# A change to a kernel

A Trainium2 kernel in raw Bass. Each change is traced through the code before it is run; then its result is given, and at the end why.

## The inputs

From the reference program:

~~~python
D_MODEL = 1024
BATCH = 1
SEQ = 256
DEPTH = 2
GRID_W = 64
CTX_LEN = 256
HEADS_A = 4
HD_A = 64
VD_A = 2 * HD_A
WIDTH_A = HEADS_A * VD_A
HEADS_B = 4
KV_HEADS_B = 2
REP_B = HEADS_B // KV_HEADS_B
HD_B = 64
WIDTH_B = HEADS_B * HD_B
WINDOW = 128
BLOCK = 128
CONV_CH = 256
CONV_K = 31
MIX_WIDTH = WIDTH_A + WIDTH_B + CONV_CH
SEG_QA = HEADS_A * 2 * HD_A
SEG_KA = HEADS_A * 2 * HD_A
SEG_VA = HEADS_A * VD_A
SEG_QB = HEADS_B * HD_B
SEG_KB = KV_HEADS_B * HD_B
SEG_VB = KV_HEADS_B * HD_B
SEG_UC = 2 * CONV_CH
IN_WIDTH = SEG_QA + SEG_KA + SEG_VA + SEG_QB + SEG_KB + SEG_VB + SEG_UC
SPLIT_POINTS = (SEG_QA,
                SEG_QA + SEG_KA,
                SEG_QA + SEG_KA + SEG_VA,
                SEG_QA + SEG_KA + SEG_VA + SEG_QB,
                SEG_QA + SEG_KA + SEG_VA + SEG_QB + SEG_KB,
                SEG_QA + SEG_KA + SEG_VA + SEG_QB + SEG_KB + SEG_VB)
N_EXPERTS = 16
N_GROUPS = 4
EXPERTS_PER_GROUP = N_EXPERTS // N_GROUPS
TOP_K = 2
def setup_inputs(seed: int = 0) -> dict:
    key = jax.random.key(seed)
    ks = jax.random.split(key, 24)
    D = D_MODEL
    def nrm(k, shape, s):
        return jax.random.normal(k, shape, jnp.float32) * s
    return {
        'x': nrm(ks[0], (BATCH, SEQ, D), 1.0),
        'c': nrm(ks[1], (BATCH, D), 1.0),
        'ctx': nrm(ks[2], (BATCH, CTX_LEN, D), 1.0),
        'c_ctx': nrm(ks[3], (D,), 1.0),
        'w_ada': nrm(ks[4], (DEPTH, D, 6 * D), 0.5 * D ** -0.5),
        'b_ada': nrm(ks[5], (DEPTH, 6 * D), 0.02),
        'g_mix': 1.0 + nrm(ks[6], (DEPTH, D), 0.05),
        'w_in': nrm(ks[7], (DEPTH, D, IN_WIDTH), D ** -0.5),
        'diff_lambda': nrm(ks[8], (DEPTH, 4, HD_A), 0.1),
        'diff_norm_g': 1.0 + nrm(ks[9], (DEPTH, VD_A), 0.05),
        'attn_sink': nrm(ks[10], (DEPTH, HEADS_B), 0.5),
        'conv_w': nrm(ks[11], (DEPTH, CONV_K, CONV_CH), CONV_K ** -0.5),
        'conv_b': nrm(ks[12], (DEPTH, CONV_CH), 0.02),
        'conv_ln_g': 1.0 + nrm(ks[13], (DEPTH, CONV_CH), 0.05),
        'conv_ln_b': nrm(ks[14], (DEPTH, CONV_CH), 0.02),
        'w_out': nrm(ks[15], (DEPTH, MIX_WIDTH, D), MIX_WIDTH ** -0.5),
        'g_ffn': 1.0 + nrm(ks[16], (DEPTH, D), 0.05),
        'router_w': nrm(ks[17], (D, N_EXPERTS), D ** -0.5),
        'router_bias': nrm(ks[18], (N_EXPERTS,), 0.01),
        'w1': nrm(ks[19], (DEPTH, N_EXPERTS, D, EXPERT_FF), D ** -0.5),
        'w3': nrm(ks[20], (DEPTH, N_EXPERTS, D, EXPERT_FF), D ** -0.5),
        'w2': nrm(ks[21], (DEPTH, N_EXPERTS, EXPERT_FF, D), EXPERT_FF ** -0.5),
        'g_final': 1.0 + nrm(ks[22], (D,), 0.05),
    }
def setup_inputs(seed=0):
    import zlib
    import numpy as np
    out = dict(_drawn_inputs(seed))
    spreads = {}
    factors = {'diff_lambda': 2.881,
     'attn_sink': 25.563,
     'conv_b': 6.345,
     'conv_ln_g': 3.389,
     'conv_ln_b': 8.0,
     'diff_norm_g': 3.422}
    for name, (base, spread) in spreads.items():
        noise = np.random.default_rng([zlib.crc32(name.encode()), seed]).standard_normal(out[name].shape)
        drawn = base * np.exp(spread * noise) if base else spread * noise
        out[name] = jnp.asarray(drawn.astype(out[name].dtype))
    for name, factor in factors.items():
        out[name] = (out[name] * factor).astype(out[name].dtype)
    return out
~~~

## The kernel

This version passes the check below. Parts that the changes do not touch are left out, as marked.

~~~python
import math
from contextlib import ExitStack
import concourse.bass as bass
import numpy as np
from concourse import mybir
P = 128
D = 1024
KD = D // P
S_LAT = 256
S_CTX = 256
TOK = S_LAT + S_CTX
TILES = TOK // P
DEPTH = 2
GRID_W = 64
HD = 64
BLK_A, BLK_B = 4, 2
BLK = BLK_A + BLK_B
VW = 512 + 128
CH = 256
KCONV = 31
PADC = KCONV // 2
E_N, E_G, E_F = 16, 4, 512
SLOT = 64
JMAX = TOK // SLOT
EPS = 1e-6
BIG = 1e30
NO_ROW = 1 << 20
WINDOW = 128
CHUNK = 512
ADA_N = 6 * D // CHUNK
IN_N = 5
OUT_N = D // CHUNK
UNITS = ADA_N + IN_N + OUT_N + 3 * E_N
RING = 6
C_ID, C_TRI, C_ONE = 0, 128, 256
C_ROPE = 384
C_MASK = C_ROPE + 2 * 128
C_I16 = C_MASK + 2 * 256
C_I4 = C_I16 + 16
C_TOK = C_I4 + 4
C_W = C_TOK + TILES
def routed(l):
    return TOK if l < DEPTH - 1 else S_LAT
def lambda_init(l):
    return 0.8 - 0.6 * math.exp(-0.3 * l)
# ... lines 46 to 68 left out
    def put(key, banks=range(8), bank=None):
        if bank is None:
            name = tuple(banks)
            bank = name[turn.get(name, 0) % len(name)]
            turn[name] = turn.get(name, 0) + 1
        plan[key] = (bank, uses[bank])
        uses[bank] += 1
# ... lines 76 to 118 left out
def in_jobs(l):
    q_tiles = TILES if l == 0 else 2
    return ([("uc", f) for f in (2, 3, 0, 1)] + [("ka", t) for t in range(TILES)] + [("b", t) for t in range(TILES)]
            + [("va", t) for t in range(TILES)] + [("qa", t) for t in range(q_tiles)])
def units_of(l):
    return [(i, u) for i in range(TILES if l == 0 else 2) for u in range(BLK)]
def t_jobs(l):
    return [(n, m) for n, (_, u) in enumerate(units_of(l)) for m in range(1 if u < BLK_A else 2)]
# ... lines 127 to 139 left out
def hybrid_moe_kernel(nc, A):
    fp32, i32 = mybir.dt.float32, mybir.dt.int32
    ALU, ACT, AX = mybir.AluOpType, mybir.ActivationFunctionType, mybir.AxisListType
    PLAN, USES = bank_plan()
    ctx = ExitStack()
    with ctx:
        def sb(name, shape, dt=fp32):
            return ctx.enter_context(nc.sbuf_tensor(name, shape, dt))
        def sem(name):
            return ctx.enter_context(nc.semaphore(name))
        def sems(name, n):
            return [sem(f"{name}_{k}") for k in range(n)]
        ring = sb("ring", [P, RING, KD, CHUNK])
        X = sb("X", [P, TILES, D])
        HT = sb("HT", [P, KD, TOK])
        gate = sb("gate", [P, 2, D])
        cst = sb("cst", [P, C_W])
        SC = sb("SC", [P, KD, 32])
        PC = sb("PC", [P, DEPTH, 15])
        NC = sb("NC", [P, DEPTH, 5])
        CW = sb("CW", [P, 2, DEPTH * KCONV])
# ... lines 161 to 165 left out
        AB = sb("AB", [P, 2, 2, KD])
        MCOL = sb("MCOL", [P, 2, 2, KD])
        half = sb("half", [P, 1])
# ... lines 169 to 180 left out
        AW = 2560 + 2 * 3072 + 1024 + 1144 + 1024 + 3840
        area = sb("area", [P, AW])
        at = [0]
        def cut(width, start=None):
            if start is not None:
                at[0] = start
            piece = area[:, at[0]:at[0] + width]
            at[0] += width
            assert at[0] <= AW, at[0]
            return piece
        V = cut(TILES * VW, 0).rearrange("p (t w) -> p t w", t=TILES)
        qT = cut(BLK * TOK).rearrange("p (b t) -> p b t", b=BLK)
        kT = cut(BLK * TOK).rearrange("p (b t) -> p b t", b=BLK)
        G = cut(2 * TOK).rearrange("p (c t) -> p c t", c=2)
        ZP_AT = at[0]
# ... lines 196 to 198 left out
        PB = cut(2048, S1).rearrange("p (b m k) -> p b m k", b=2, m=2)
        aT = cut(1024).rearrange("p (b k) -> p b k", b=2)
        O = [cut(BLK * P), area[:, ZP_AT:ZP_AT + BLK * P]]
        RT = cut(1024, S1).rearrange("p (b k) -> p b k", b=2)
        ST = cut(1024).rearrange("p (b k) -> p b k", b=2)
        bias12 = cut(1024).rearrange("p (b k) -> p b k", b=2)
        mst = cut(512)
        YS = cut(TILES * D, 0).rearrange("p (t d) -> p t d", t=TILES)
        bias0 = cut(512)
        mst0 = cut(512)
        PR = cut(128)
        CR = cut(128)
        CRS = cut(128)
        CWR = cut(256)
        DL = cut(DEPTH * 4 * HD).rearrange("p (l a d) -> p l a d", l=DEPTH, a=4)
        DLP = cut(DEPTH * 2 * HD).rearrange("p (l a d) -> p l a d", l=DEPTH, a=2)
        MR = cut(128)
        SI = cut(512).bitcast(i32)
        BC = cut(2 * 2 * D, 0).rearrange("p (c v d) -> p c v d", c=2, v=2)
        GF = cut(D)
# ... lines 219 to 221 left out
        R_AT = at[0]
        RW = 64
        def rt_tile(width):
            return cut(width)
        e_s, e_b, e_v, e_t, e_eq = (rt_tile(RW).rearrange("p (t e) -> p t e", e=E_N) for _ in range(5))
        oh = [rt_tile(RW).rearrange("p (t e) -> p t e", e=E_N) for _ in range(2)]
        MM = rt_tile(RW).rearrange("p (t e) -> p t e", e=E_N)
# ... lines 229 to 236 left out
        ROWI = rt_tile(2 * TILES).bitcast(i32).rearrange("p (k t) -> p k t", k=2)
# ... lines 238 to 242 left out
        TBi = TBf.bitcast(i32)
        DR = cut(4).bitcast(i32)
        gidx = cut(1).bitcast(i32)
        sidx = cut(1).bitcast(i32)
        xg = cut(D)
        YM_AT = at[0]
        xT = cut(KD * SLOT, 0).rearrange("p (k s) -> p k s", k=KD)
# ... lines 250 to 253 left out
        Y = cut(2 * TILES * D // 2, 0).rearrange("p (k b d) -> p k b d", k=2, b=2)
        GFIN = cut(D, 4096)
        ps = ctx.enter_context(nc.psum_tensor("ps", [P, 8, CHUNK], fp32))
        B_XT, B_GT, B_W13, B_W2 = 0, 1, 2, 3
        modD = nc.dram_tensor("mod_rows", [DEPTH, 2, 6 * D], fp32).ap()
        h2D = [nc.dram_tensor(f"h2_rows_{l}", [routed(l), D], fp32).ap() for l in range(DEPTH)]
        yD = [nc.dram_tensor(f"expert_rows_{l}", [2 * routed(l), D], fp32).ap() for l in range(DEPTH)]
        slotD = [nc.dram_tensor(f"slot_rows_{l}", [SLOT * E_N * JMAX, 4], i32).ap() for l in range(DEPTH)]
# ... lines 262 to 267 left out
        x_in = sem("x_in")
# ... lines 269 to 287 left out
        ln_v = sems("ln_variance", DEPTH)
        ln_r = sems("ln_rstd", DEPTH)
# ... lines 290 to 311 left out
        gath = sems("tokens_gathered", DEPTH)
        xt_full = sems("xT_product", DEPTH)
        xt_rdy = sems("xT_copied", DEPTH)
        gt_full = sems("gT_product", DEPTH)
        gt_rdy = sems("gT_copied", DEPTH)
        w13_full = sems("w13_product", DEPTH)
        si_rdy = sems("silu_made", DEPTH)
        g_rdy = sems("hidden_made", DEPTH)
        w2_full = sems("w2_product", DEPTH)
        y_rdy = sems("y_copied", DEPTH)
        scat = sems("y_scattered", DEPTH)
        y_in = sems("y_in", DEPTH)
        comb = sems("y_added", DEPTH)
        pe_passed = sem("pe_waits_passed")
        pool_passed = sem("pool_waits_passed")
        fin_ss = sem("final_squares")
        fin_rs = sem("final_rstd")
        fin_g = sem("final_gain_in")
        fin_o = sem("final_made")
        stored = sem("output_stored")
        def bank(key):
            return ps[:, PLAN[key][0], :]
        def claim(pe, key):
            b, u = PLAN[key]
            if u:
                pe.wait_ge(evict[b], u)
        def made(ins, key):
            ins.then_inc(full[PLAN[key][0]], 1)
        def wait_made(e, key):
            b, u = PLAN[key]
            e.wait_ge(full[b], u + 1)
        def taken(ins, key):
            ins.then_inc(evict[PLAN[key][0]], 1)
        def wait_taken(e, key):
            b, u = PLAN[key]
            e.wait_ge(evict[b], u + 1)
        def barrier(e, n):
            e.drain().then_inc(phase, 1)
            e.wait_ge(phase, 4 * n)
        def hold(e, semaphore, value, passed):
            e.wait_ge(semaphore, value)
            e.sem_inc(passed, 1)
        def bar(l, k):
            return 6 * l + k
# ... lines 356 to 358 left out
        U_ADA = [0, 1, 2, 3] + [4 + IN_N + k for k in range(8)]
        U_IN = {"uc": 4, "ka": 5, "b": 6, "va": 7, "qa": 8}
        IN_COL = {"qa": 0, "ka": 1, "va": 2, "b": 3, "uc": 4}
        U_OUT = 4 + IN_N + 8
        U_MOE = U_OUT + OUT_N
        def slot(l, n):
            return (UNITS * l + n) % RING
        def use(l, n):
            return (UNITS * l + n) // RING
        def arrived(e, l, n):
            e.wait_ge(ring_full[slot(l, n)], 16 * (use(l, n) + 1))
# ... lines 370 to 373 left out
        w2_v = A["w2"].rearrange("l e (k p) n -> l e p k n", p=P)
        block = ctx.enter_context(nc.Block())
        @block.sync
        def _(sp):
            def load(l, n, src):
                if use(l, n):
                    sp.wait_ge(ring_free[slot(l, n)], use(l, n))
                sp.dma_start(ring[:, slot(l, n)], src).then_inc(ring_full[slot(l, n)], 16)
            for l in range(DEPTH):
                order = sorted([(U_ADA[j], w_ada_v[l, :, :, j * CHUNK:(j + 1) * CHUNK]) for j in range(ADA_N)]
                               + [(U_IN[s], w_in_v[l, :, :, IN_COL[s] * CHUNK:(IN_COL[s] + 1) * CHUNK]) for s in U_IN]
                               + [(U_OUT + h, w_out_v[l, :, :, h * CHUNK:(h + 1) * CHUNK]) for h in range(OUT_N)],
                               key=lambda x: x[0])
                for n, src in order:
                    load(l, n, src)
                with sp.Fori(0, E_N // 2) as i:
                    for q in range(2):
                        e = 2 * i + q
                        for w in range(3):
                            n = U_MOE + 3 * q + w
                            sp.wait_ge(ring_free[slot(l, n)], i + use(l, n))
                            dst = ring[:, slot(l, n)]
                            if w < 2:
                                src = w13_v[w][l, bass.ds(e, 1)].squeeze(0)
                            else:
                                src = w2_v[l, bass.ds(e, 1)].squeeze(0)
                                dst = dst.rearrange("p k n -> p (k n)").rearrange("p (k n) -> p k n", k=4)
                            sp.dma_start(dst, src).then_inc(ring_full[slot(l, n)], 16)
        @block.gpsimd
        def _(pool):
            g = nc.gpsimd
            g.memset(half[:], -0.5)
            g.memset(SC[:], 0.0)
            sv = SI.rearrange("p (r w) -> p r w", w=4)
            g.memset(sv, 0)
            pool.drain()
            g.memset(sv[:, :, 1:2], NO_ROW)
            pool.drain().then_inc(setup, 1)
            pool.wait_ge(setup, 1)
            for l in range(DEPTH):
                pool.dma_start(slotD[l].rearrange("(p r) w -> p (r w)", p=SLOT), SI[0:SLOT, :]).then_inc(si_out, 16)
            def rsqrt(out, s_, m_, n):
                g.tensor_scalar(m_, s_, 1.0 / n, EPS, ALU.mult, ALU.add)
                pool.drain()
                return g.tensor_tensor(out, m_, half[:].to_broadcast(list(out.shape)), ALU.pow)
            for l in range(DEPTH):
                nq = TILES if l == 0 else 2
                conds = 2 if l == 0 else 1
                def load_bias(dst, q):
                    for j in range(4):
                        col = (4 * q + j) * CHUNK
                        pool.dma_start(dst[32 * j:32 * j + 32, :],
                                       A["b_ada"][l:l + 1, col:col + CHUNK].broadcast_to([32, CHUNK])).then_inc(bias_in[l], 16)
                def store_mod(src, q):
                    pool.wait_ge(mod_sb[l], q + 1)
                    for j in range(4):
                        col = (4 * q + j) * CHUNK
                        pool.dma_start(modD[l, :, col:col + CHUNK], src[32 * j:32 * j + 2, :]).then_inc(mod_out[l][q], 16)
                load_bias(bias0, 0)
                pool.wait_ge(ss_done[l], 1)
# ... lines 434 to 441 left out
                barrier(pool, bar(l, 1))
                g.memset(zpad[:, :, :, 0:PADC], 0.0)
                g.memset(zpad[:, :, :, PADC + S_LAT:], 0.0).then_inc(pads[l], 1)
                load_bias(bias12[:, 0], 1)
                load_bias(bias12[:, 1], 2)
                store_mod(mst, 1)
                pool.wait_ge(ln_v[l], 1)
                n_ln = TOK if l == 0 else S_LAT
                g.tensor_tensor(G[:, 1, 0:n_ln], G[:, 0, 0:n_ln], half[:].to_broadcast([P, n_ln]), ALU.pow).then_inc(ln_r[l], 1)
                store_mod(mst, 2)
                for q in (1, 2):
                    pool.wait_ge(mod_out[l][q], 64)
                barrier(pool, bar(l, 2))
                for cnd in range(conds):
                    pool.dma_start(gate[:, cnd], modD[l, cnd:cnd + 1, 2 * D:3 * D].broadcast_to([P, D])).then_inc(gate_in[l], 16)
# ... lines 457 to 468 left out
                for k in range(2):
                    for i in range(nq):
                        pool.indirect_dma_start(slotD[l], bass.IndirectOffsetOnAxis(ap=ROWI[:, k, i:i + 1], axis=0),
                                                PLi[:, k, i, :], None).then_inc(slot_out[l], 16)
                pool.wait_ge(slot_out[l], 16 * 2 * nq)
                pool.dma_start(TBi[0:SLOT, :], slotD[l].rearrange("(p r) w -> p (r w)", p=SLOT)).then_inc(tb_in[l], 16)
                barrier(pool, bar(l, 4))
                for cnd in range(conds):
                    pool.dma_start(gate[:, cnd], modD[l, cnd:cnd + 1, 5 * D:6 * D].broadcast_to([P, D])).then_inc(gate_in[l], 16)
                g.memset(DR[0:SLOT, :], NO_ROW)
                g.memset(ym[0:SLOT, :], 0.0)
                pool.drain().then_inc(init_m[l], 1)
                pool.wait_ge(tb_in[l], 16)
                pool.wait_ge(h2_out[l], 16 * nq)
                done = pool.alloc_register(f"pool_blocks_{l}")
                pool.reg_mov(done, 0)
                def scatter(b):
                    g.tensor_copy(sidx[0:SLOT, :], DR[0:SLOT, bass.ds((b + 2) % 4, 1)])
                    pool.drain()
                    pool.indirect_dma_start(yD[l], bass.IndirectOffsetOnAxis(ap=sidx[0:SLOT, :], axis=0), ym[0:SLOT, :], None,
                                            bounds_check=2 * routed(l) - 1, oob_is_err=False).then_inc(scat[l], 16)
                def step(col):
                    b = pool.snap(done)
                    hold(pool, xt_full[l], b + 1, pool_passed)
                    pool.reg_add(done, done, 1)
                    g.tensor_copy(gidx[0:SLOT, :], TBi[0:SLOT, bass.ds(4 * col, 1)])
                    g.tensor_copy(DR[0:SLOT, bass.ds(b % 4, 1)], TBi[0:SLOT, bass.ds(4 * col + 1, 1)])
                    pool.drain()
                    pool.indirect_dma_start(xg[0:SLOT, :], None, h2D[l], bass.IndirectOffsetOnAxis(ap=gidx[0:SLOT, :], axis=0)).then_inc(gath[l], 16)
                    hold(pool, y_rdy[l], b + 1, pool_passed)
                    scatter(b)
                with pool.Fori(0, E_N) as e:
                    blocks = pool.value_load(nb[0:1, bass.ds(e, 1)], min_val=0, max_val=JMAX)
                    step(e * JMAX)
                    with pool.If(blocks > 1):
                        with pool.Fori(1, blocks) as j:
                            step(e * JMAX + j)
                b = pool.snap(done)
                hold(pool, y_rdy[l], b + 1, pool_passed)
                scatter(b)
                hold(pool, y_rdy[l], b + 2, pool_passed)
                scatter(b + 1)
                hold(pool, scat[l], 16 * b + 32, pool_passed)
                barrier(pool, bar(l, 5))
                y_v = yD[l].rearrange("(k t p) d -> p k t d", k=2, p=P)
# ... lines 514 to 525 left out
        def _(act):
# ... lines 527 to 529 left out
            def par(dst, src):
                act.dma_start(dst, src).then_inc(par_in, 16)
# ... lines 532 to 537 left out
            par(CWR[0:DEPTH * KCONV, :], A["conv_w"].rearrange("l k c -> (l k) c"))
            par(DL.rearrange("p l a d -> p (l a d)"),
                A["diff_lambda"].rearrange("l a d -> (l a d)").rearrange("(o n) -> o n", o=1).broadcast_to([P, DEPTH * 4 * HD]))
            par(rw[:], A["router_w"].rearrange("(k p) e -> p k e", p=P))
            par(rb[:], A["router_bias"].rearrange("(o n) -> o n", o=1).broadcast_to([P, E_N]))
            par(sink[:].rearrange("p l h -> p (l h)"), A["attn_sink"].rearrange("l h -> (l h)").rearrange("(o n) -> o n", o=1).broadcast_to([P, DEPTH * 4]))
            act.dma_start(X[:, 0:2], A["x"].rearrange("b (t p) d -> p (b t) d", p=P)).then_inc(x_in, 16)
            act.dma_start(X[:, 2:4], A["ctx"].rearrange("b (t p) d -> p (b t) d", p=P)).then_inc(x_in, 16)
            act.wait_ge(par_in, 16 * N_PAR)
            s.activation(CRS[0:16, :], CR[0:16, :], ACT.Silu).then_inc(c_silu, 1)
            act.wait_ge(lam_sum, 1)
            s.activation(lamx[:], lamx[:], ACT.Exp).then_inc(lam_exp, 1)
            for l in range(DEPTH):
                nq = TILES if l == 0 else 2
                n_ln = TOK if l == 0 else S_LAT
                if l == 0:
                    act.wait_ge(x_in, 32)
                for t in range(TILES):
                    last = s.activation(YS[:, t], X[:, t], ACT.Square, accum_out=ss[:, t:t + 1])
# ... lines 557 to 568 left out
                def st_free(job):
                    k = staged.index(job)
                    if k >= 2:
                        wait_made(act, ("inT", l) + staged[k - 2])
                def copy_T(job):
                    seg, t = job
                    key = ("inT", l) + job
                    wait_made(act, key)
                    src = bank(key).rearrange("p (b t) -> p b t", b=4)
                    cols = slice(t * P, (t + 1) * P)
                    if seg == "b":
                        if t < 2 or l == 0:
                            s.activation(qT[:, 4:6, cols], src[:, 0:2], ACT.Identity)
                        last = s.activation(kT[:, 4:6, cols], src[:, 2:4], ACT.Identity)
                    else:
                        last = s.activation((qT if seg == "qa" else kT)[:, 0:4, cols], src, ACT.Identity)
                    taken(last, key)
                prev = None
                for job in in_jobs(l):
# ... lines 588 to 598 left out
                    elif seg in ("ka", "qa") and t >= 2:
                        wait_made(act, key)
                        st_free(job)
                        taken(s.activation(stg, bank(key), ACT.Identity), key)
                    elif seg == "b" and t >= 2:
                        wait_made(act, key)
                        st_free(job)
                        if l == 0:
                            s.activation(stg[:, 0:256], bank(key)[:, 0:256], ACT.Identity)
                        for a in range(2):
                            s.activation(stg[:, 256 + a * 64:].rearrange("p (j d) -> p j d", d=64)[:, 0::2],
                                         bank(key)[:, 256:384].rearrange("p (j d) -> p j d", d=64), ACT.Identity)
                        taken(s.activation(V[:, t, 512:640], bank(key)[:, 384:512], ACT.Identity), key)
                    if prev:
                        copy_T(prev)
                    prev = job if job in staged else None
                if prev:
                    copy_T(prev)
                act.wait_ge(ln_d[l], 1)
                s.activation(G[:, :, 0:n_ln], acc[:, :, 0:n_ln], ACT.Square).then_inc(ln_sq[l], 1)
                act.wait_ge(ln_n[l], 1)
                for c2 in range(2):
                    last = s.activation(G[:, c2, 0:n_ln], acc[:, c2, 0:n_ln], ACT.Exp, bias=NC[:, l, 2 + c2:3 + c2], scale=NC[:, l, c2:c2 + 1])
                last.then_inc(ln_e[l], 1)
                barrier(act, bar(l, 2))
                units, tj = units_of(l), t_jobs(l)
                def exps(n):
                    i, u = units[n]
                    kw = TOK if i < 2 else S_CTX
                    b = n % 2
                    act.wait_ge(nm_done[l], n + 1)
# ... lines 630 to 644 left out
                def copy_aT(k):
                    n, m = tj[k]
                    kw = TOK if units[n][0] < 2 else S_CTX
                    key = ("T", l, k)
                    wait_made(act, key)
                    if k >= 2:
                        wait_made(act, ("O", l, k - 2))
                    taken(s.activation(aT[:, k % 2, 0:kw], bank(key)[:, 0:kw], ACT.Identity), key)
                def mixed(i):
                    cols = slice(i * P, (i + 1) * P)
                    wait_made(act, ("MA", l, i))
                    taken(s.activation(HT[:, 0:4, cols], bank(("MA", l, i)).rearrange("p (b t) -> p b t", b=4), ACT.Identity,
                                       scale=NC[:, l, 4:5]), ("MA", l, i))
                    wait_made(act, ("MB", l, i))
                    taken(s.activation(HT[:, 4:6, cols], bank(("MB", l, i))[:, 0:256].rearrange("p (b t) -> p b t", b=2), ACT.Identity), ("MB", l, i))
# ... lines 660 to 667 left out
                def second(i):
                    act.wait_ge(x_add[l], i + 1)
                    s.activation(H2[:, i], X[:, i], ACT.Square, accum_out=ss[:, i:i + 1]).then_inc(ss2[l], 1)
                def route(i):
                    act.wait_ge(h2_done[l], i + 1)
                    act.dma_start(h2D[l].rearrange("(t p) d -> t p d", p=P)[i], H2[:, i]).then_inc(h2_out[l], 16)
                    for h in range(2):
                        key = ("h2T", l, i, h)
                        wait_made(act, key)
                        if i:
                            wait_made(act, ("rt", l, i - 1))
                        taken(s.activation(hTr[:, 4 * h:4 * h + 4], bank(key).rearrange("p (b t) -> p b t", b=4), ACT.Identity), key)
                    key = ("rt", l, i)
                    wait_made(act, key)
                    taken(s.activation(e_t[:, i], bank(key)[:, 0:E_N], ACT.Exp, scale=-1.0), key)
# ... lines 683 to 688 left out
                barrier(act, bar(l, 4))
                act.wait_ge(nb_ready[l], 1)
                done = act.alloc_register(f"act_blocks_{l}")
                act.reg_mov(done, 0)
                def step():
                    b = act.snap(done)
                    act.wait_ge(xt_full[l], b + 2)
                    s.activation(xT.rearrange("p k s -> p (k s)"), ps[:, B_XT, :], ACT.Identity).then_inc(xt_rdy[l], 1)
                    act.wait_ge(w13_full[l], b + 1)
                    s.activation(sg[0:SLOT, :], ps[0:SLOT, B_W13, :], ACT.Silu).then_inc(si_rdy[l], 1)
                    act.reg_add(done, done, 1)
                with act.Fori(0, E_N) as e:
                    blocks = act.value_load(nb[0:1, bass.ds(e, 1)], min_val=0, max_val=JMAX)
                    step()
                    with act.If(blocks > 1):
# ... lines 704 to 717 left out
        def _(dve):
# ... lines 719 to 740 left out
            for l in range(DEPTH):
# ... lines 742 to 745 left out
                def mod_rows(q, bias, dst):
                    key = ("ada", l, q)
                    wait_made(dve, key)
                    dve.wait_ge(bias_in[l], 64 * (1 if q == 0 else 3))
                    if q == 2:
                        dve.wait_ge(mod_out[l][1], 64)
                    taken(v.tensor_tensor(dst, bank(key), bias, ALU.add), key)
                    dve.drain().then_inc(mod_sb[l], 1)
# ... lines 754 to 789 left out
                def conv(n):
                    for _ in range(n):
                        next(taps, None)
# ... lines 793 to 847 left out
                for c2 in range(2):
                    last = v.scalar_tensor_tensor(acc[:, c2, 0:n_ln], bank(key)[:, 0:n_ln], -1.0 / CH, acc[:, c2, 0:n_ln], ALU.mult, ALU.add)
                taken(last, key)
                dve.drain().then_inc(ln_d[l], 1)
                mod_rows(1, bias12[:, 0], mst)
                key = ("var", l)
                wait_made(dve, key)
                taken(v.tensor_scalar(G[:, 0, 0:n_ln], bank(key)[:, 0:n_ln], 1.0 / CH, EPS, ALU.mult, ALU.add), key)
                dve.drain().then_inc(ln_v[l], 1)
                dve.wait_ge(ln_r[l], 1)
                for c2 in range(2):
                    last = v.tensor_tensor(acc[:, c2, 0:n_ln], acc[:, c2, 0:n_ln], G[:, 1, 0:n_ln], ALU.mult)
                last.then_inc(ln_n[l], 1)
                mod_rows(2, bias12[:, 1], mst)
                dve.wait_ge(ln_e[l], 1)
                v.tensor_scalar(G[:, :, 0:n_ln], G[:, :, 0:n_ln], 1.0, None, ALU.add)
                for c2 in range(2):
                    v.tensor_scalar(acc[:, c2, 0:n_ln], acc[:, c2, 0:n_ln], PC[:, l, 11 + c2:12 + c2], PC[:, l, 13 + c2:14 + c2], ALU.mult, ALU.add)
                dve.drain()
                v.reciprocal(G[:, :, 0:n_ln], G[:, :, 0:n_ln])
                dve.drain()
                wait_made(dve, ("in", l) + in_jobs(l)[-1])
                v.tensor_tensor(HT[:, 6:8, 0:n_ln], acc[:, :, 0:n_ln], G[:, :, 0:n_ln], ALU.mult)
                barrier(dve, bar(l, 2))
                units, tj = units_of(l), t_jobs(l)
# ... lines 873 to 899 left out
                def probs(n):
# ... lines 901 to 910 left out
                    else:
                        dve.wait_ge(ex_done[l], sum(1 for _, x_ in units[:n + 1] if x_ >= BLK_A))
                        v.tensor_tensor(sums[:, b], sums[:, b], es[:, b], ALU.add)
                        dve.drain()
                        v.reciprocal(rec[:, n % 4], sums[:, b]).then_inc(pr_done[l], 1)
                def take_o(k):
                    n, m = tj[k]
# ... lines 918 to 929 left out
                def head_norm(i):
                    dve.wait_ge(o_rs[l], i + 1)
                    oa = O[i % 2][:, 0:512].rearrange("p (h d) -> p h d", h=4)
                    v.tensor_tensor(oa, oa, rs4[:, i % 2].unsqueeze(2).to_broadcast([P, 4, P]), ALU.mult).then_inc(o_done[l], 1)
                for st_ in attention_steps(l):
                    if st_[0] == "S":
# ... lines 936 to 947 left out
                def add_out(i):
                    cnd = i // 2
                    if i == 0:
                        dve.wait_ge(gate_in[l], 16 * conds)
                    for h in range(OUT_N):
                        key = ("wo", l, i, h)
                        wait_made(dve, key)
                        taken(v.tensor_tensor(tmp[:, h], bank(key), gate[:, cnd, h * CHUNK:(h + 1) * CHUNK], ALU.mult), key)
                    dve.drain()
                    v.tensor_tensor(X[:, i], X[:, i], tmp.rearrange("p b k -> p (b k)"), ALU.add)
                    dve.drain().then_inc(x_add[l], 1)
                def make_h2(i):
                    cnd = i // 2
                    dve.wait_ge(rs2[l], i + 1)
                    v.scalar_tensor_tensor(H2[:, i], X[:, i], rstd[:, i:i + 1], BC[:, cnd, 1], ALU.mult, ALU.mult)
                    dve.drain()
                    v.tensor_tensor(H2[:, i], H2[:, i], BC[:, cnd, 0], ALU.add).then_inc(h2_done[l], 1)
# ... lines 965 to 973 left out
                def T3(x_, n=E_N):
                    return x_[:, 0:nq]
                def over(x_, n):
                    return x_[:, 0:nq].unsqueeze(2).to_broadcast([P, nq, n])
                def consts(c0, n):
                    return cst[:, c0:c0 + n].unsqueeze(1).to_broadcast([P, nq, n])
# ... lines 980 to 1001 left out
                def first_max(val, n, c_iota, mxv, eq, cand, low, out):
                    v.tensor_reduce(mxv[:, 0:nq], T3(val), AX.X, ALU.max)
                    dve.drain()
                    v.tensor_tensor(T3(eq), T3(val), over(mxv, n), ALU.is_ge)
                    dve.drain()
                    v.scalar_tensor_tensor(T3(cand), T3(eq), -float(n), consts(c_iota, n), ALU.mult, ALU.add)
                    dve.drain()
                    v.tensor_reduce(low[:, 0:nq], T3(cand), AX.X, ALU.min)
                    dve.drain()
                    v.tensor_tensor(T3(out), T3(cand), over(low, n), ALU.is_equal)
                    dve.drain()
# ... lines 1013 to 1049 left out
                dve.drain()
                v.tensor_scalar(nbi[0:1, :], nbi[0:1, :], float(SLOT - 1), None, ALU.add)
                v.tensor_scalar(ji[:, :, 0:nq], rki[:, :, 0:nq], 6, None, ALU.arith_shift_right)
                v.tensor_scalar(pi[:, :, 0:nq], rki[:, :, 0:nq], SLOT - 1, None, ALU.bitwise_and)
                dve.drain()
                v.tensor_scalar(nb[0:1, :], nbi[0:1, :], 6, None, ALU.arith_shift_right)
# ... lines 1056 to 1060 left out
                v.tensor_scalar(ROWI[:, :, 0:nq], rowf[:, :, 0:nq], float(E_N * JMAX), None, ALU.add)
                dve.drain().then_inc(pl_done[l], 1)
                barrier(dve, bar(l, 4))
                dve.drain().then_inc(nb_ready[l], 1)
                dve.wait_ge(init_m[l], 1)
                dve.wait_ge(tb_in[l], 16)
                dve.sem_inc(y_rdy[l], 2)
                done = dve.alloc_register(f"dve_blocks_{l}")
                dve.reg_mov(done, 0)
                def copy_gT(b):
                    dve.wait_ge(gt_full[l], b)
                    v.tensor_copy(gT.rearrange("p k s -> p (k s)"), ps[:, B_GT, 0:4 * SLOT]).then_inc(gt_rdy[l], 1)
                def copy_y(b):
                    dve.wait_ge(w2_full[l], b)
                    dve.wait_ge(scat[l], 16 * b + 16)
                    v.tensor_copy(ym[0:SLOT, 0:CHUNK], ps[0:SLOT, B_W2, :])
                    v.tensor_copy(ym[0:SLOT, CHUNK:D], ps[SLOT:P, B_W2, :]).then_inc(y_rdy[l], 1)
                def step(col, first=False):
                    b = dve.snap(done)
                    if not first:
                        copy_gT(b)
                    dve.wait_ge(si_rdy[l], b + 1)
                    v.scalar_tensor_tensor(gg[0:SLOT, :], sg[0:SLOT, :], TBf[0:SLOT, bass.ds(4 * col + 2, 1)], ps[SLOT:P, B_W13, :],
                                           ALU.mult, ALU.mult).then_inc(g_rdy[l], 1)
                    if not first:
                        copy_y(b)
                    dve.reg_add(done, done, 1)
                def expert(e, first=False):
                    blocks = dve.value_load(nb[0:1, bass.ds(e, 1)], min_val=0, max_val=JMAX)
                    step(e * JMAX, first)
                    with dve.If(blocks > 1):
                        with dve.Fori(1, blocks) as j:
                            step(e * JMAX + j)
# ... lines 1094 to 1116 left out
        def _(pe):
            t_ = nc.tensor
            def mm(out, lhsT, rhs, first, last_):
                return t_.matmul(out, lhsT, rhs, start=first, stop=last_)
            pe.wait_ge(cst_in, 16)
# ... lines 1122 to 1130 left out
            def ada(l, q):
                key = ("ada", l, q)
                claim(pe, key)
                for j in range(4):
                    arrived(pe, l, U_ADA[4 * q + j])
                for k in range(KD):
                    for j in range(4):
                        last = mm(bank(key)[32 * j:32 * j + 32, :], SC[:, k], ring[:, slot(l, U_ADA[4 * q + j]), k], k == 0, k == KD - 1)
                made(last, key)
                for j in range(4):
                    pe.drain().then_inc(ring_free[slot(l, U_ADA[4 * q + j])], 1)
            for l in range(DEPTH):
# ... lines 1143 to 1159 left out
                def transposes(job):
                    key = ("inT", l) + job
                    wait_taken(pe, ("in", l) + job)
                    claim(pe, key)
                    stg = ST[:, staged.index(job) % 2]
                    for b in range(2 if job[0] == "b" and job[1] >= 2 and l else 0, 4):
                        last = t_.transpose(bank(key)[:, b * P:(b + 1) * P], stg[:, b * P:(b + 1) * P], ident)
                    made(last, key)
# ... lines 1168 to 1290 left out
                def gT_product(b, free=()):
                    hold(pe, g_rdy[l], b, pe_passed)
                    for k in range(4):
                        last = t_.transpose(ps[:, B_GT, k * SLOT:(k + 1) * SLOT], gg[0:SLOT, k * P:(k + 1) * P], ident[0:SLOT, 0:SLOT])
                        if k < len(free):
                            last.then_inc(ring_free[free[k]], 1)
                    last.then_inc(gt_full[l], 1)
                def w2_product(b, sl, until=None):
                    pe.wait_ge(gt_rdy[l], b)
                    pe.wait_ge(y_rdy[l], b + 1)
                    if until is not None:
                        pe.wait_ge(ring_full[sl], until)
                    w = ring[:, sl].rearrange("p k n -> p (k n)").rearrange("p (k n) -> p k n", k=4)
                    for k in range(4):
                        for h in range(2):
                            last = mm(ps[64 * h:64 * h + 64, B_W2, :], gT[:, k], w[:, k, h * CHUNK:(h + 1) * CHUNK], k == 0, k == 3)
                    last.then_inc(w2_full[l], 1)
                def step(slots, prev_slot, waits, free=(), first=False):
                    b = pe.snap(done)
                    hold(pe, gath[l], 16 * b + 16, pe_passed)
                    for k in range(KD):
                        last = t_.transpose(ps[:, B_XT, k * SLOT:(k + 1) * SLOT], xg[0:SLOT, k * P:(k + 1) * P], ident[0:SLOT, 0:SLOT])
                        if k < len(free):
                            last.then_inc(ring_free[free[k]], 1)
                    last.then_inc(xt_full[l], 1)
                    if not first:
                        gT_product(b)
                    pe.wait_ge(xt_rdy[l], b + 1)
                    if waits:
                        for q in range(2):
                            pe.wait_ge(ring_full[slots[q]], waits[q])
                    for k in range(KD):
                        for h in range(2):
                            last = mm(ps[64 * h:64 * h + 64, B_W13, :], xT[:, k], ring[:, slots[h], k], k == 0, k == KD - 1)
                    last.then_inc(w13_full[l], 1)
                    if not first:
                        w2_product(b, prev_slot, waits[2] if waits else None)
                    pe.reg_add(done, done, 1)
                def expert(i, q, first=False):
                    e = 2 * i + q
                    n = [U_MOE + 3 * q + w for w in range(3)]
                    sl = [slot(l, x_) for x_ in n]
                    waits = [16 * (use(l, x_) + i) + 16 for x_ in n[:2]]
                    before = n[0] - 1
                    waits.append(16 * (use(l, before) + i) + 16)
                    free = []
                    if not first:
                        free = [slot(l, n[0] - 3), slot(l, n[0] - 2)]
                        if not (isinstance(i, int) and e < 2):
                            free.append(slot(l, n[0] - 4))
                    blocks = pe.value_load(nb[0:1, bass.ds(e, 1)], min_val=0, max_val=JMAX)
                    step(sl, slot(l, before), waits, free, first)
                    with pe.If(blocks > 1):
                        hold(pe, ring_full[sl[2]], 16 * (use(l, n[2]) + i) + 16, pe_passed)
                        with pe.Fori(1, blocks):
                            step(sl, sl[2], None)
# ... lines 1347 to 1358 left out
N_PAR = 2 + 5 * DEPTH + 5
_NAMES = ["x", "c", "ctx", "c_ctx", "w_ada", "b_ada", "g_mix", "w_in", "diff_lambda", "diff_norm_g", "attn_sink", "conv_w", "conv_b",
          "conv_ln_g", "conv_ln_b", "w_out", "g_ffn", "router_w", "router_bias", "w1", "w3", "w2", "g_final"]
def kernel(**inputs):
# ... lines 1363 to 1365 left out
    arrays, A = {}, {}
    for name in _NAMES:
        a = np.ascontiguousarray(inputs[name])
        arrays[f"in_{name}"] = a
        A[name] = nc.dram_tensor(f"in_{name}", a.shape, mybir.dt.from_np(a.dtype), kind="ExternalInput").ap()
    arrays["in_cst"] = constants()
    A["cst"] = nc.dram_tensor("in_cst", arrays["in_cst"].shape, mybir.dt.float32, kind="ExternalInput").ap()
    A["out"] = nc.dram_tensor("out", (1, S_LAT, D), mybir.dt.float32, kind="ExternalOutput").ap()
# ... lines 1374 to 1376 left out
~~~

## The check

Each version is built for the chip and then run in the instruction-level simulator with its race detector on. The run must end, and the outputs must be finite and agree with the reference within bounds. A version can fail by a data race, a semaphore race, a deadlock, NaN or inf, wrong values, a read of memory that it has not written, or a refusal by the build. The simulator fills memory that was never written with NaN and refuses most reads of bytes that still belong to an earlier tile.

## Change 1, to the kernel above

~~~diff
--- before.py
+++ after.py
@@ -322,6 +322,9 @@
         scat = sems("y_scattered", DEPTH)
         y_in = sems("y_in", DEPTH)
         comb = sems("y_added", DEPTH)
+        pool_chain = sem("pool_chain")
+        gidx_set = sems("gather_rows_set", DEPTH)
+        sidx_set = sems("scatter_rows_set", DEPTH)
         pe_passed = sem("pe_waits_passed")
         pool_passed = sem("pool_waits_passed")
         fin_ss = sem("final_squares")
@@ -379,6 +382,8 @@
                 if use(l, n):
                     sp.wait_ge(ring_free[slot(l, n)], use(l, n))
                 sp.dma_start(ring[:, slot(l, n)], src).then_inc(ring_full[slot(l, n)], 16)
+            sp.dma_start(X[:, 0:2], A["x"].rearrange("b (t p) d -> p (b t) d", p=P)).then_inc(x_in, 16)
+            sp.dma_start(X[:, 2:4], A["ctx"].rearrange("b (t p) d -> p (b t) d", p=P)).then_inc(x_in, 16)
             for l in range(DEPTH):
                 order = sorted([(U_ADA[j], w_ada_v[l, :, :, j * CHUNK:(j + 1) * CHUNK]) for j in range(ADA_N)]
                                + [(U_IN[s], w_in_v[l, :, :, IN_COL[s] * CHUNK:(IN_COL[s] + 1) * CHUNK]) for s in U_IN]
@@ -402,19 +407,22 @@
         @block.gpsimd
         def _(pool):
             g = nc.gpsimd
+            chain = [0]
+            def link(ins):
+                chain[0] += 1
+                ins.then_inc(pool_chain, 1)
+                pool.wait_ge(pool_chain, chain[0])
             g.memset(half[:], -0.5)
             g.memset(SC[:], 0.0)
             sv = SI.rearrange("p (r w) -> p r w", w=4)
-            g.memset(sv, 0)
-            pool.drain()
+            link(g.memset(sv, 0))
             g.memset(sv[:, :, 1:2], NO_ROW)
             pool.drain().then_inc(setup, 1)
             pool.wait_ge(setup, 1)
             for l in range(DEPTH):
                 pool.dma_start(slotD[l].rearrange("(p r) w -> p (r w)", p=SLOT), SI[0:SLOT, :]).then_inc(si_out, 16)
             def rsqrt(out, s_, m_, n):
-                g.tensor_scalar(m_, s_, 1.0 / n, EPS, ALU.mult, ALU.add)
-                pool.drain()
+                link(g.tensor_scalar(m_, s_, 1.0 / n, EPS, ALU.mult, ALU.add))
                 return g.tensor_tensor(out, m_, half[:].to_broadcast(list(out.shape)), ALU.pow)
             for l in range(DEPTH):
                 nq = TILES if l == 0 else 2
@@ -445,9 +453,6 @@
                 load_bias(bias12[:, 0], 1)
                 load_bias(bias12[:, 1], 2)
                 store_mod(mst, 1)
-                pool.wait_ge(ln_v[l], 1)
-                n_ln = TOK if l == 0 else S_LAT
-                g.tensor_tensor(G[:, 1, 0:n_ln], G[:, 0, 0:n_ln], half[:].to_broadcast([P, n_ln]), ALU.pow).then_inc(ln_r[l], 1)
                 store_mod(mst, 2)
                 for q in (1, 2):
                     pool.wait_ge(mod_out[l][q], 64)
@@ -483,17 +488,17 @@
                 done = pool.alloc_register(f"pool_blocks_{l}")
                 pool.reg_mov(done, 0)
                 def scatter(b):
-                    g.tensor_copy(sidx[0:SLOT, :], DR[0:SLOT, bass.ds((b + 2) % 4, 1)])
-                    pool.drain()
+                    g.tensor_copy(sidx[0:SLOT, :], DR[0:SLOT, bass.ds((b + 2) % 4, 1)]).then_inc(sidx_set[l], 1)
+                    hold(pool, sidx_set[l], b + 1, pool_passed)
                     pool.indirect_dma_start(yD[l], bass.IndirectOffsetOnAxis(ap=sidx[0:SLOT, :], axis=0), ym[0:SLOT, :], None,
                                             bounds_check=2 * routed(l) - 1, oob_is_err=False).then_inc(scat[l], 16)
                 def step(col):
                     b = pool.snap(done)
                     hold(pool, xt_full[l], b + 1, pool_passed)
                     pool.reg_add(done, done, 1)
-                    g.tensor_copy(gidx[0:SLOT, :], TBi[0:SLOT, bass.ds(4 * col, 1)])
-                    g.tensor_copy(DR[0:SLOT, bass.ds(b % 4, 1)], TBi[0:SLOT, bass.ds(4 * col + 1, 1)])
-                    pool.drain()
+                    g.tensor_copy(gidx[0:SLOT, :], TBi[0:SLOT, bass.ds(4 * col, 1)]).then_inc(gidx_set[l], 1)
+                    g.tensor_copy(DR[0:SLOT, bass.ds(b % 4, 1)], TBi[0:SLOT, bass.ds(4 * col + 1, 1)]).then_inc(gidx_set[l], 1)
+                    hold(pool, gidx_set[l], 2 * b + 2, pool_passed)
                     pool.indirect_dma_start(xg[0:SLOT, :], None, h2D[l], bass.IndirectOffsetOnAxis(ap=gidx[0:SLOT, :], axis=0)).then_inc(gath[l], 16)
                     hold(pool, y_rdy[l], b + 1, pool_passed)
                     scatter(b)
@@ -541,8 +546,6 @@
             par(rw[:], A["router_w"].rearrange("(k p) e -> p k e", p=P))
             par(rb[:], A["router_bias"].rearrange("(o n) -> o n", o=1).broadcast_to([P, E_N]))
             par(sink[:].rearrange("p l h -> p (l h)"), A["attn_sink"].rearrange("l h -> (l h)").rearrange("(o n) -> o n", o=1).broadcast_to([P, DEPTH * 4]))
-            act.dma_start(X[:, 0:2], A["x"].rearrange("b (t p) d -> p (b t) d", p=P)).then_inc(x_in, 16)
-            act.dma_start(X[:, 2:4], A["ctx"].rearrange("b (t p) d -> p (b t) d", p=P)).then_inc(x_in, 16)
             act.wait_ge(par_in, 16 * N_PAR)
             s.activation(CRS[0:16, :], CR[0:16, :], ACT.Silu).then_inc(c_silu, 1)
             act.wait_ge(lam_sum, 1)
@@ -616,6 +619,8 @@
                     copy_T(prev)
                 act.wait_ge(ln_d[l], 1)
                 s.activation(G[:, :, 0:n_ln], acc[:, :, 0:n_ln], ACT.Square).then_inc(ln_sq[l], 1)
+                act.wait_ge(ln_v[l], 1)
+                s.activation(G[:, 1, 0:n_ln], G[:, 0, 0:n_ln], ACT.Sqrt).then_inc(ln_r[l], 1)
                 act.wait_ge(ln_n[l], 1)
                 for c2 in range(2):
                     last = s.activation(G[:, c2, 0:n_ln], acc[:, c2, 0:n_ln], ACT.Exp, bias=NC[:, l, 2 + c2:3 + c2], scale=NC[:, l, c2:c2 + 1])
@@ -692,8 +697,6 @@
                 act.reg_mov(done, 0)
                 def step():
                     b = act.snap(done)
-                    act.wait_ge(xt_full[l], b + 2)
-                    s.activation(xT.rearrange("p k s -> p (k s)"), ps[:, B_XT, :], ACT.Identity).then_inc(xt_rdy[l], 1)
                     act.wait_ge(w13_full[l], b + 1)
                     s.activation(sg[0:SLOT, :], ps[0:SLOT, B_W13, :], ACT.Silu).then_inc(si_rdy[l], 1)
                     act.reg_add(done, done, 1)
@@ -855,6 +858,8 @@
                 taken(v.tensor_scalar(G[:, 0, 0:n_ln], bank(key)[:, 0:n_ln], 1.0 / CH, EPS, ALU.mult, ALU.add), key)
                 dve.drain().then_inc(ln_v[l], 1)
                 dve.wait_ge(ln_r[l], 1)
+                v.reciprocal(G[:, 1, 0:n_ln], G[:, 1, 0:n_ln])
+                dve.drain()
                 for c2 in range(2):
                     last = v.tensor_tensor(acc[:, c2, 0:n_ln], acc[:, c2, 0:n_ln], G[:, 1, 0:n_ln], ALU.mult)
                 last.then_inc(ln_n[l], 1)
@@ -1064,7 +1069,7 @@
                 dve.drain().then_inc(nb_ready[l], 1)
                 dve.wait_ge(init_m[l], 1)
                 dve.wait_ge(tb_in[l], 16)
-                dve.sem_inc(y_rdy[l], 2)
+                dve.sem_inc(y_rdy[l], 1)
                 done = dve.alloc_register(f"dve_blocks_{l}")
                 dve.reg_mov(done, 0)
                 def copy_gT(b):
@@ -1077,12 +1082,17 @@
                     v.tensor_copy(ym[0:SLOT, CHUNK:D], ps[SLOT:P, B_W2, :]).then_inc(y_rdy[l], 1)
                 def step(col, first=False):
                     b = dve.snap(done)
+                    dve.wait_ge(xt_full[l], b + 2)
+                    v.tensor_copy(xT.rearrange("p k s -> p (k s)"), ps[:, B_XT, :]).then_inc(xt_rdy[l], 1)
                     if not first:
                         copy_gT(b)
                     dve.wait_ge(si_rdy[l], b + 1)
                     v.scalar_tensor_tensor(gg[0:SLOT, :], sg[0:SLOT, :], TBf[0:SLOT, bass.ds(4 * col + 2, 1)], ps[SLOT:P, B_W13, :],
                                            ALU.mult, ALU.mult).then_inc(g_rdy[l], 1)
-                    if not first:
+                    if first:
+                        dve.wait_ge(scat[l], 16)
+                        dve.sem_inc(y_rdy[l], 1)
+                    else:
                         copy_y(b)
                     dve.reg_add(done, done, 1)
                 def expert(e, first=False):
~~~

### Trace

1. The hunks, in order.
 - Five new semaphores: `pool_chain`, and `gidx_set` and `sidx_set`, two each.
 - The two `X` loads move from the act queue to the sp queue, still on `x_in`.
 - Pool: `link` replaces drains after the `sv` memset and inside `rsqrt` (`pool_chain`).
 - Pool: the `ALU.pow` on `G[:, 1]` goes, with its `ln_v` wait and `ln_r` increment.
 - Pool: `scatter` and `step` use `sidx_set` and `gidx_set` instead of drains.
 - Act: its `X` loads go. A `Sqrt` of `G[:, 0]` into `G[:, 1]` appears between `ln_v` and `ln_r`. The `xT` copy with its `xt_full` wait goes.
 - Dve: a reciprocal of `G[:, 1]`, `y_rdy` seeded with 1 instead of 2, the `xT` copy out of `B_XT`, and in the first step a `scat` wait of 16 followed by the other `y_rdy` increment.

2. Semaphore budget. The Trainium skill's overview page gives 256 per core. Five are added. The declarations are partly left out, so no exact total can be formed. About seventy lines of mostly pairs, with the ring and bank groups, suggest a total under the 256 on the core, of which some are reserved. No refusal follows from the printed lines.

3. `X` loads. Can a reader start early? `act.wait_ge(x_in, 32)` at l == 0 needs the full 16 from both transfers, so sharing one semaphore is harmless. The loads write `X` from sp before any ring load and depend on nothing. `par` counts on `par_in` alone, so `16 * N_PAR` is unaffected. The printed first reader is the `Square` after that wait.

4. Setup memsets. The old drain also covered `half` and `SC`. Now `memset(sv, 0)` is waited for, `pool_chain >= 1`, before the overlapping write of `sv[:, :, 1:2]`. The later `pool.drain().then_inc(setup, 1)` with `wait_ge(setup, 1)` covers all four memsets before the slot store reads `SI` and before `rsqrt` reads `half`.

5. `rsqrt`. `link` increments on completion of `tensor_scalar` and waits for the running static count, so the pow reads a finished `m_`. The GPSIMD page says consecutive Pool instructions are not a barrier between cores and asks for a wait on the producer's semaphore; that is what stands here. `chain[0]` is a Python count; the printed uses are in unrolled code. Calls in left-out lines are not guessed at.

6. Layer norm. Act squares `acc` into both halves of `G` and signals `ln_sq`. The variance product is consumed by dve after `wait_made(dve, ("var", l))`, so PE has finished reading `G`. Dve writes `G[:, 0]`, drains, and raises `ln_v`. Act waits `ln_v` and writes the root to `G[:, 1]`, raising `ln_r` to 1. Dve waits, inverts in place, drains, and multiplies. Act's `Exp` overwrites `G` only after `ln_n`, which the last multiply raises.
 Is the value right? The input is var / 256 + EPS, positive; the reciprocal of the root equals the power -0.5. The ScalarE page measured a 58 ULP maximum for sqrt on [1,2), harmless here.

7. Does that move deadlock? Act now stops at `ln_v`, but it stopped at `ln_n` before, which itself depended on `ln_v`. Dve reaches `ln_v` after `mod_rows(1, ...)`, which needs `bias_in` of 192 from pool; pool issues those loads before `store_mod(mst, 1)`. `mod_rows(2, ...)` needs `mod_out[l][1]` of 64, which pool issues once `mod_sb` reaches 2. No cycle appears.

8. Pool `step`, b = 0: `xt_full >= 1`, two copies, `gidx_set >= 2`, gather. For b = 1 the target is 4, for b = 10 it is 22; each trip adds exactly 2. Rewriting `gidx` while the previous gather reads it is closed by `xt_full >= b + 1`: transposes of block b-1 followed the full `gath` count. The same line protects `xg`.

9. `scatter(b)` is the (b+1)th, and its wait is b+1. After N blocks the tail calls N and N+1, giving N+1 and N+2. The `DR` column (b+2) % 4 was written in trip b-2 and already waited for, or is the drained `NO_ROW`. Can `sidx` be overwritten under an active scatter? For b >= 2, `y_rdy >= b + 1` follows `copy_y(b - 1)`, which waited `scat >= 16 * b`, all earlier scatters. For b = 1 it rests on the new seed, next.

10. The `y_rdy` sequence. Seed 1 lets `scatter(0)` go. In the first dve step `scat >= 16` must pass before the value becomes 2. Only `scatter(0)` can fill that count, because `scatter(1)` needs 2. Then `copy_y(1)` waits `scat >= 32` and raises 3; generally `copy_y(b)` raises b+2. PE's `w2_product(1)` needs 2 and gets it. Thus `sidx` at b = 1 is protected, and totals match the old seed of 2 for every later b.

11. Could the first dve step block forever? It needs `scatter(0)`, which needs `y_rdy` 1 (already given) and the gather of block 0 to have been issued. Pool's step 1 needs `xt_full` 2, which PE raises at block 0. PE's step 1 then waits `g_rdy` 1, raised before the new dve wait. Progress holds.

12. The `xT` copy on dve. At b = 0 it waits `xt_full >= 2`, at b = 10 `>= 12`. PE raises b+2 at the transposes of block b, before `gT_product(b)`, whose needed `g_rdy` b came from dve's preceding trip. So the copy precedes `copy_gT(b)` without a cycle.
 Does it overwrite `xT` during block b-1's products? Dve passed `si_rdy >= b`, which act raised after `w13_full >= b`. Closed by that chain. PE refills `B_XT` only after passing `xt_rdy >= b + 1`, so no bank conflict. VectorE may read PSUM, and the shape is [128, 512] on both sides.

13. Act after losing the copy: its `sg` write still follows `w13_full >= b + 1`, and PE's product for b follows `g_rdy >= b`, after dve finished with `sg` and `B_W13`. The `xT` area is first written by dve after barrier 4. The inner `Fori` calls the same dve `step`, so every block gets its copy. The tail of dve is left out, but its count obligations are unchanged.

14. Weighing: no fault was reached. The riskiest new access is dve's write of `xT` each block, closed by `dve.wait_ge(si_rdy[l], b + 1)` of the preceding trip; the reduced `y_rdy` seed is closed by `dve.wait_ge(scat[l], 16)`. The forecast is a pass, with the left-out lines as the remaining doubt.

Verdict before the run: it passes the check (chance of passing: 88 in 100).

### Result

The version passed the check.

## Why change 1 passed

A near version failed with a data race:

~~~text
RaceCondition: Single-core race (core 0)
WRITE(area) without proper synchronization with prior op READ(area) that updates y_scattered_0 to 16, but this WRITE only waited on y_scattered_0 >= 0.
Prior Instruction I-409 :  PL DMACopy out=[dt.float32@expert_rows_0_set:[[1024, 1024], [1, 1024]]] in=[dt.float32@area_set+1792:[[15736, 64], [1, 1024]], dt.int32@area_set+12581:[[15736, 64], [1, 1]], R[Pool_val_1023_407]] queue=qPoolDynamic mode=Copy oob_is_err=False cce_op=AluOpType.bypass single_packet=False ant_dge_precooked=False  update:S[y_scattered_0]+=16
[cut]
~~~

From that version to this one:

~~~diff
--- before.py
+++ after.py
@@ -1070,5 +1070,5 @@
                 dve.wait_ge(init_m[l], 1)
                 dve.wait_ge(tb_in[l], 16)
-                dve.sem_inc(y_rdy[l], 2)
+                dve.sem_inc(y_rdy[l], 1)
                 done = dve.alloc_register(f"dve_blocks_{l}")
                 dve.reg_mov(done, 0)
@@ -1090,5 +1090,8 @@
                     v.scalar_tensor_tensor(gg[0:SLOT, :], sg[0:SLOT, :], TBf[0:SLOT, bass.ds(4 * col + 2, 1)], ps[SLOT:P, B_W13, :],
                                            ALU.mult, ALU.mult).then_inc(g_rdy[l], 1)
-                    if not first:
+                    if first:
+                        dve.wait_ge(scat[l], 16)
+                        dve.sem_inc(y_rdy[l], 1)
+                    else:
                         copy_y(b)
                     dve.reg_add(done, done, 1)
~~~

The easiest break is in `scatter`, where the second call rewrites `sidx` while the first scatter may still read it. The kernel before the change seeded `y_rdy` with 2 and had no scatter count before block 1's `sidx` copy. What stood between was `pool.drain()`, in `step` after the `gidx` and `DR` copies; likely that satisfied the checker. The change removes those drains.

The near version kept the seed of 2, so `hold(pool, y_rdy[l], b + 1, pool_passed)` passed at b = 1 with no scatter finished. The message names a READ of `area` by the DMA into `expert_rows_0`, the one taking `y_scattered_0` to 16: the first scatter. The write waited only for 0. The writer is cut; likely it is the `sidx` copy of `scatter(1)`, since `copy_y(1)` waits `scat` 32.

Here the seed is 1. `dve.wait_ge(scat[l], 16)` precedes the second increment, so pool reaches 2 only after the first scatter lands. Afterwards `copy_y(b - 1)` waits `scat` 16 * b before raising `y_rdy` to b + 1. The deciding rule is the message's: a write over bytes that a DMA reads needs synchronization with that DMA, and here a wait on its semaphore gives it. The DMA page likewise names the completion semaphore as the author's ordering.

The trace in hindsight. The forecast was right. Steps 9 and 10 decided it: the second `sidx` write rests on the new seed, and the `scat` wait of 16 orders it behind the first scatter. Step 14 ranks the `xT` write as riskiest; the near run points to `sidx`, which the trace also closed. Step 2's semaphore estimate was a guess, and steps 8, 11 and 12 rest on a starting `xt_full` count whose increment is left out. The pass settles, for the simulator, that the build accepts the semaphores and that the run ends. It settles nothing about the chip: not run.

To carry over. When drains around a software-issued indirect DMA are replaced by semaphore waits on the copies, check in the first trips that rewriting the DMA's offset buffer still waits for the previous DMA's own completion, especially where a seeded count lets early trips through.
